# Triangular-inverse levels of the RWKV chunk solve: full-width products, their PSUM banks and the waits between tensor, vector and scalar engines

A Trainium2 kernel in raw Bass, reviewed for correctness before it was run.

## The reference

~~~python
import jax, jax.numpy as jnp
from jax import lax
import numpy as np
D_MODEL = 1024
BATCH = 1
SEQ = 256
DEPTH = 1
PLE_DIM = 256
HEAD_DIM = 64
FOX_HEADS = 8
RWKV_HEADS = 8
FOX_WIDTH = FOX_HEADS * HEAD_DIM
RWKV_WIDTH = RWKV_HEADS * HEAD_DIM
MIX_WIDTH = FOX_WIDTH + RWKV_WIDTH
Q_BLOCK = 128
DECAY_LORA = 64
ICLR_LORA = 64
GATE_LORA = 128
FOX_IN = 4 * FOX_WIDTH + FOX_HEADS
RWKV_IN = 3 * RWKV_WIDTH + DECAY_LORA + ICLR_LORA + GATE_LORA
IN_WIDTH = FOX_IN + RWKV_IN
FOX_SPLIT_IDX = (FOX_WIDTH, 2 * FOX_WIDTH, 3 * FOX_WIDTH, 4 * FOX_WIDTH)
RWKV_SPLIT_IDX = (RWKV_WIDTH, 2 * RWKV_WIDTH, 3 * RWKV_WIDTH,
                  3 * RWKV_WIDTH + DECAY_LORA, 3 * RWKV_WIDTH + DECAY_LORA + ICLR_LORA)
N_EXPERTS = 32
TOP_K = 4
EXPERT_FF = 1024
SWIGLU_LIMIT = 7.0
SWIGLU_ALPHA = 1.702
MOE_BLOCK = 256
NORM_EPS = 1e-6
GN_EPS = 64e-5
kernel_name = "fox_rwkv7_hybrid_moe_ple_block"
def rmsnorm(x, g):
    xf = x.astype(jnp.float32)
    y = xf * lax.rsqrt(jnp.mean(xf * xf, axis=-1, keepdims=True) + NORM_EPS)
    return (y * g.astype(jnp.float32)).astype(x.dtype)
def token_shift(z):
    return jnp.pad(z[:, :-1], ((0, 0), (1, 0), (0, 0)))
def fox_attention(q, k, v, log_f):
    B, S, H, Dh = q.shape
    nblk = S // Q_BLOCK
    c = jnp.cumsum(log_f, axis=1)
    c_keys = c.transpose(0, 2, 1)
    qb = q.reshape(B, nblk, Q_BLOCK, H, Dh).transpose(1, 0, 2, 3, 4)
    cb = c.reshape(B, nblk, Q_BLOCK, H).transpose(1, 0, 3, 2)
    kpos = jnp.arange(S)
    scale = HEAD_DIM ** -0.5
    def block(args):
        i, q_i, c_i = args
        s = jnp.einsum('bqhd,bkhd->bhqk', q_i, k, preferred_element_type=jnp.float32) * scale
        s = s + (c_i[..., :, None] - c_keys[..., None, :])
        qpos = i * Q_BLOCK + jnp.arange(Q_BLOCK)
        s = jnp.where(kpos[None, :] <= qpos[:, None], s, -jnp.inf)
        pr = jax.nn.softmax(s, axis=-1)
        return jnp.einsum('bhqk,bkhd->bqhd', pr.astype(v.dtype), v)
    out = lax.map(block, (jnp.arange(nblk), qb, cb))
    return out.transpose(1, 0, 2, 3, 4).reshape(B, S, H, Dh)
def rwkv7_recurrence(r, w, k, v, a, b):
    B, S, H, N = r.shape
    def step(state, inp):
        r_t, w_t, k_t, v_t, a_t, b_t = inp
        sa = jnp.einsum('bhvk,bhk->bhv', state, a_t)
        state = (state * w_t[:, :, None, :] + sa[..., None] * b_t[:, :, None, :]
                 + v_t[..., None] * k_t[:, :, None, :])
        return state, jnp.einsum('bhvk,bhk->bhv', state, r_t)
    xs = tuple(t.transpose(1, 0, 2, 3) for t in (r, w, k, v, a, b))
    _, y = lax.scan(step, jnp.zeros((B, H, N, N), jnp.float32), xs)
    return y.transpose(1, 0, 2, 3)
def rwkv7_time_mix(z_all, mu, w0, w2, a0, a2, g2, k_k, k_a, r_k, ln_w, ln_b):
    B, S, _ = z_all.shape
    f32 = jnp.float32
    z = (z_all + (token_shift(z_all) - z_all) * mu).astype(f32)
    r, k, v, zw, za, zg = jnp.split(z, RWKV_SPLIT_IDX, axis=-1)
    w_log = -jax.nn.softplus(-(w0.astype(f32) + jnp.tanh(zw) @ w2.astype(f32))) - 0.5
    decay = jnp.exp(-jnp.exp(w_log))
    a = jax.nn.sigmoid(a0.astype(f32) + za @ a2.astype(f32))
    g = jax.nn.sigmoid(zg) @ g2.astype(f32)
    heads = lambda t: t.reshape(B, S, RWKV_HEADS, HEAD_DIM)
    kk = heads(k * k_k.astype(f32))
    kk = kk / jnp.maximum(jnp.sqrt(jnp.sum(kk * kk, axis=-1, keepdims=True)), 1e-12)
    k = k * (1.0 + (a - 1.0) * k_a.astype(f32))
    rh, kh, vh, ah = heads(r), heads(k), heads(v), heads(a)
    y = rwkv7_recurrence(rh, heads(decay), kh, vh, -kk, kk * ah)
    mean = jnp.mean(y, axis=-1, keepdims=True)
    var = jnp.mean(jnp.square(y - mean), axis=-1, keepdims=True)
    y = ((y - mean) * lax.rsqrt(var + GN_EPS)).reshape(B, S, RWKV_WIDTH)
    y = y * ln_w.astype(f32) + ln_b.astype(f32)
    bonus = jnp.sum(rh * kh * r_k.astype(f32), axis=-1, keepdims=True) * vh
    y = (y + bonus.reshape(B, S, RWKV_WIDTH)) * g
    return y.astype(z_all.dtype)
def moe_ffn(h, w_router, b_router, w_gu, b_gu, w_down, b_down):
    B, S, D = h.shape
    xt = h.reshape(-1, D)
    N = xt.shape[0]
    NK = N * TOP_K
    logits = (xt @ w_router).astype(jnp.float32) + b_router.astype(jnp.float32)
    top_val, top_idx = lax.top_k(logits, TOP_K)
    gates = jax.nn.softmax(top_val, axis=-1)
    flat_e = top_idx.reshape(-1)
    flat_tok = jnp.arange(NK) // TOP_K
    order = jnp.argsort(flat_e)
    e_sorted, tok_sorted, g_sorted = flat_e[order], flat_tok[order], gates.reshape(-1)[order]
    counts = jnp.bincount(flat_e, length=N_EXPERTS)
    group_start = jnp.cumsum(counts) - counts
    padded = ((counts + MOE_BLOCK - 1) // MOE_BLOCK) * MOE_BLOCK
    pad_end = jnp.cumsum(padded)
    pad_start = pad_end - padded
    dest = pad_start[e_sorted] + (jnp.arange(NK) - group_start[e_sorted])
    n_blocks = -(-NK // MOE_BLOCK) + N_EXPERTS
    P = n_blocks * MOE_BLOCK
    pad_tok = jnp.full((P,), N, jnp.int32).at[dest].set(tok_sorted.astype(jnp.int32))
    pad_gate = jnp.zeros((P,), jnp.float32).at[dest].set(g_sorted)
    block_e = jnp.clip(jnp.searchsorted(pad_end, jnp.arange(n_blocks) * MOE_BLOCK, side='right'),
                       0, N_EXPERTS - 1)
    def expert_block(args):
        idx, gt, e = args
        xb = jnp.take(xt, idx, axis=0, mode='fill', fill_value=0)
        hh = (xb @ w_gu[e] + b_gu[e]).astype(jnp.float32)
        glu = jnp.minimum(hh[:, :EXPERT_FF], SWIGLU_LIMIT)
        lin = jnp.clip(hh[:, EXPERT_FF:], -SWIGLU_LIMIT, SWIGLU_LIMIT)
        act = (glu * jax.nn.sigmoid(SWIGLU_ALPHA * glu) * (lin + 1.0)).astype(xt.dtype)
        return (act @ w_down[e] + b_down[e]).astype(jnp.float32) * gt[:, None]
    y_pad = lax.map(expert_block, (pad_tok.reshape(n_blocks, MOE_BLOCK),
                                   pad_gate.reshape(n_blocks, MOE_BLOCK), block_e))
    out = jnp.zeros((N, D), jnp.float32).at[pad_tok].add(y_pad.reshape(P, D), mode='drop')
    return out.astype(h.dtype).reshape(B, S, D)
def setup_inputs(seed: int = 0) -> dict:
    key = jax.random.key(seed)
    ks = iter(jax.random.split(key, 40))
    L = DEPTH
    f32 = jnp.float32
    def nrm(shape, scale):
        return jax.random.normal(next(ks), shape, f32) * scale
    def gain(shape):
        return 1.0 + nrm(shape, 0.05)
    def unif(shape, lo, hi):
        return jax.random.uniform(next(ks), shape, f32, minval=lo, maxval=hi)
    return {
        "x": nrm((BATCH, SEQ, D_MODEL), 1.0),
        "p": nrm((DEPTH, BATCH, SEQ, PLE_DIM), 1.0),
        "mix_norm": gain((L, D_MODEL)),
        "w_in": nrm((L, D_MODEL, IN_WIDTH), D_MODEL ** -0.5),
        "fox_f_bias": unif((L, FOX_HEADS), 1.0, 5.0),
        "fox_q_norm": gain((L, HEAD_DIM)),
        "fox_k_norm": gain((L, HEAD_DIM)),
        "rwkv_mu": unif((L, RWKV_IN), 0.0, 1.0),
        "rwkv_w0": unif((L, RWKV_WIDTH), -6.5, -1.5),
        "rwkv_w2": nrm((L, DECAY_LORA, RWKV_WIDTH), 0.1),
        "rwkv_a0": nrm((L, RWKV_WIDTH), 0.1),
        "rwkv_a2": nrm((L, ICLR_LORA, RWKV_WIDTH), 0.1),
        "rwkv_g2": nrm((L, GATE_LORA, RWKV_WIDTH), GATE_LORA ** -0.5),
        "rwkv_k_k": 0.85 + nrm((L, RWKV_WIDTH), 0.02),
        "rwkv_k_a": 1.0 + nrm((L, RWKV_WIDTH), 0.02),
        "rwkv_r_k": nrm((L, RWKV_HEADS, HEAD_DIM), 0.1),
        "rwkv_ln_w": gain((L, RWKV_WIDTH)),
        "rwkv_ln_b": nrm((L, RWKV_WIDTH), 0.01),
        "w_out": nrm((L, MIX_WIDTH, D_MODEL), MIX_WIDTH ** -0.5),
        "moe_norm": gain((L, D_MODEL)),
        "w_router": nrm((L, D_MODEL, N_EXPERTS), D_MODEL ** -0.5),
        "b_router": nrm((L, N_EXPERTS), 0.01),
        "w_gu": nrm((L, N_EXPERTS, D_MODEL, 2 * EXPERT_FF), D_MODEL ** -0.5),
        "b_gu": nrm((L, N_EXPERTS, 2 * EXPERT_FF), 0.01),
        "w_down": nrm((L, N_EXPERTS, EXPERT_FF, D_MODEL), EXPERT_FF ** -0.5),
        "b_down": nrm((L, N_EXPERTS, D_MODEL), 0.01),
        "ple_norm": gain((L, D_MODEL)),
        "w_ple_gate": nrm((L, D_MODEL, D_MODEL), D_MODEL ** -0.5),
        "w_ple_proj": nrm((L, PLE_DIM, D_MODEL), PLE_DIM ** -0.5),
        "final_norm": gain((D_MODEL,)),
    }
def reference(x, p, mix_norm, w_in, fox_f_bias, fox_q_norm, fox_k_norm, rwkv_mu, rwkv_w0, rwkv_w2,
              rwkv_a0, rwkv_a2, rwkv_g2, rwkv_k_k, rwkv_k_a, rwkv_r_k, rwkv_ln_w, rwkv_ln_b, w_out,
              moe_norm, w_router, b_router, w_gu, b_gu, w_down, b_down, ple_norm, w_ple_gate,
              w_ple_proj, final_norm):
    B, S, _ = x.shape
    for i in range(DEPTH):
        h = rmsnorm(x, mix_norm[i])
        z = h @ w_in[i]
        z_fox, z_rwkv = z[..., :FOX_IN], z[..., FOX_IN:]
        fq, fk, fv, fog, ff = jnp.split(z_fox, FOX_SPLIT_IDX, axis=-1)
        hd = lambda t: t.reshape(B, S, FOX_HEADS, HEAD_DIM)
        q = rmsnorm(hd(fq), fox_q_norm[i])
        k = rmsnorm(hd(fk), fox_k_norm[i])
        log_f = jax.nn.log_sigmoid(ff.astype(jnp.float32) + fox_f_bias[i].astype(jnp.float32))
        fox_out = fox_attention(q, k, hd(fv), log_f).reshape(B, S, FOX_WIDTH) * jax.nn.sigmoid(fog)
        rwkv_out = rwkv7_time_mix(z_rwkv, rwkv_mu[i], rwkv_w0[i], rwkv_w2[i], rwkv_a0[i], rwkv_a2[i],
                                  rwkv_g2[i], rwkv_k_k[i], rwkv_k_a[i], rwkv_r_k[i],
                                  rwkv_ln_w[i], rwkv_ln_b[i])
        x = x + jnp.concatenate([fox_out, rwkv_out], axis=-1) @ w_out[i]
        x = x + moe_ffn(rmsnorm(x, moe_norm[i]), w_router[i], b_router[i], w_gu[i], b_gu[i],
                        w_down[i], b_down[i])
        gate = jax.nn.sigmoid(rmsnorm(x, ple_norm[i]) @ w_ple_gate[i])
        x = x + gate * (p[i] @ w_ple_proj[i])
    return rmsnorm(x, final_norm)
_drawn_inputs = setup_inputs
def setup_inputs(seed=0):
    import zlib
    import numpy as np
    out = dict(_drawn_inputs(seed))
    spreads = {}
    factors = {'fox_q_norm': 3.666,
     'fox_k_norm': 3.784,
     'rwkv_k_k': 2.892,
     'rwkv_ln_b': 4.426,
     'b_gu': 8.0,
     'b_down': 8.0,
     'ple_norm': 6.95}
    for name, (base, spread) in spreads.items():
        noise = np.random.default_rng([zlib.crc32(name.encode()), seed]).standard_normal(out[name].shape)
        drawn = base * np.exp(spread * noise) if base else spread * noise
        out[name] = __import__('jax').numpy.asarray(drawn.astype(out[name].dtype))
    for name, factor in factors.items():
        out[name] = (out[name] * factor).astype(out[name].dtype)
    return out
~~~

## The kernel before

This version passed the check below.

Parts that the change does not touch are left out, as marked.

~~~python
from contextlib import ExitStack
import concourse.bass as bass
from concourse import mybir
F32 = mybir.dt.float32
F16 = mybir.dt.float16
I32 = mybir.dt.int32
ALU = mybir.AluOpType
ACT = mybir.ActivationFunctionType
AX = mybir.AxisListType
P = 128
D = 1024
SEQ = 256
TB = SEQ // P
KD = D // P
PLE = 256
HD = 64
NHEAD = 8
NJ = NHEAD * HD // P
CH = 64
NC = SEQ // CH
NE = 32
TOPK = 4
FF = 1024
KF = FF // P
LIMIT = 7.0
SALPHA = 1.702
EPS = 1e-6
GN_EPS = 64e-5
DECAY = 0.6065306597126334
SLOTS = 64
NCH = SEQ // SLOTS
NITEM = NE + SEQ * TOPK // SLOTS
IW = NITEM + 1
NSLOT = 6
PW = 512
FAR = 1000.0
PLACE = (8, 9, 0, 1, 2, 10, 3, 6, 11, 7, 4, 5, 12, 13, 14)
NEXTRA = 3
NHALF = 7
PAD = -3.0e38
FOXW, RW0 = NHEAD * HD, 4 * NHEAD * HD + NHEAD
ZP = [(RW0 + 3 * FOXW, 256), (RW0 + FOXW, PW), (RW0, PW), (RW0 + 2 * FOXW, PW),
      (0, PW), (FOXW, PW), (3 * FOXW, PW), (2 * FOXW, PW)]
Z_PIECE = [0] * 2 + [1] * 4 + [2] * 4 + [3] * 4 + [4] * 4 + [5] * 4 + [6] * 4
NZ = len(Z_PIECE)
N_SHIFT = 14
Z_DONE = [2, 6, 10, 14, 18, 22, 26, NZ + 3]
# ... lines 48 to 53 left out
CONST, NCONST = layout([("blk", P), ("inclT", CH), ("strictT", CH), ("m0", CH)]
                       + [(f"m{k}T", CH) for k in range(6)]
                       + [("eye", CH), ("causal", P), ("reset", SEQ), ("tri", P), ("ones", SEQ),
                          ("iota_s", 2 * SLOTS), ("delta", NHEAD), ("iota_i", IW), ("thr", 1), ("fold", NE), ("fold8", NHEAD), ("eval", P),
                          ("far", P)])
PARAM, NPARAM = layout([("mix", KD), ("moe", KD), ("ple", KD), ("mu", N_SHIFT), ("w0", NJ), ("a0", NJ), ("k_k", NJ),
                        ("k_a", NJ), ("r_k", NJ), ("ln_w", NJ), ("ln_b", NJ), ("qn", 1), ("kn", 1), ("fb", 1), ("ident", P)])
NPAIR = NHEAD // 2
LEVELS = range(1, 6)
ASIDE = ("zh", "qsq", "ffa", "fc", "qn", "kn", "ffe", "qexp", "kexp", "fg")
MIX_ORDER = [("z", 18), ("z", 19), ("ma", 0), ("z", 20), ("aa", 0), ("z", 21), ("z", 22),
# ... lines 65 to 72 left out
PE_STEPS = ([f"hT{k}" for k in range(KD)] + ["z0", "z1"] + [f"z{n}" for n in range(2, 7)] + ["uwua"]
# ... lines 74 to 77 left out
ON_VECTOR = {"ma": ["at"], "aa": ["aa", "mq1", "cen"], "qsq": ["qsq"], "ffa": ["ffabs"], "fc": ["fc"],
             "qn": ["qn", "ksqf"], "kn": ["kn"]}
ON_SCALAR = {"qss": ["qln"], "kss": ["kln"], "qexp": ["qrs"], "kexp": ["krs"],
             "ff": ["ffh"], "ffe": ["ffe", "ffl"], "fg": ["fg"]}
mixv, mixa = [], []
for kind, n in MIX_ORDER:
# ... lines 84 to 87 left out
    elif kind == "q":
        mixv += [f"mq{n + 1}"] * (n < 5) + {3: ["mks"], 5: ["mki"]}.get(n, [])
        mixa += [f"q{n}"] + {1: ["kp"], 2: ["vp"], 4: ["bp"]}.get(n, [])
    elif kind in ("t", "tt"):
        mixv += [f"t{n}"] * (kind == "t") + [f"tt{n}"]
# ... lines 93 to 106 left out
DVE_STEPS = (["init", "hn0", "hn1"] + [f"hT{k}" for k in range(0, KD, 2)]
# ... lines 108 to 111 left out
ACT_STEPS = (["ssq0", "rstd0", "ssq1", "rstd1"] + [f"hT{k}" for k in range(1, KD, 2)]
# ... lines 113 to 115 left out
def fox_rwkv7_moe_ple(nc, t, out):
    with ExitStack() as ctx:
        def sb(name, shape, dt=F32):
            return ctx.enter_context(nc.sbuf_tensor(name, shape, dt))
        def sem(name):
            return ctx.enter_context(nc.semaphore(name))
        PS = ctx.enter_context(nc.psum_tensor("PS", [P, 8, 512], F32))
        PSF = PS[:, :, :].rearrange("p b n -> p (b n)")
# ... lines 124 to 128 left out
        B = sb("B", [P, 15, D])
        FG = sb("FG", [P, NJ, SEQ])
        FV = sb("FV", [P, TB, FOXW])
        rz = sb("rz", [P, 4, SEQ + 4])
        LZ = sb("LZ", [P, 2, SEQ])
        lora = sb("lora", [P, 2 * FOXW])
        wff = sb("wff", [P, KD, NHEAD])
        wr = sb("wr", [P, KD, NE])
        brt = sb("brt", [P, NE])
        S = sb("S", [P, 2, NJ * HD])
        XU = sb("XU", [P, 2, NJ * HD])
        WC = sb("WC", [P, NJ * NC])
        col = sb("col", [P, 32])
        epsc = sb("epsc", [P, 4])
        stash = sb("stash", [P, 9 * PW])
        EI = sb("EI", [1, 64], I32)
        RI = sb("RI", [P, IW, TB])
        GI = sb("GI", [P, IW, TB])
        bT = FG[:, 0:2, :].rearrange("p a b -> p (a b)")
        def c_(name):
            return con[:, CONST[name][0]:CONST[name][1]]
        def p_(name, i=0):
            a = PARAM[name][0] + i
            return prm[:, a:a + 1]
        ident = prm[:, PARAM["ident"][0]:PARAM["ident"][1]]
        def flat(i):
            return B[:, PLACE[i], :]
        def b4(i):
            return flat(i).rearrange("p (j t) -> p j t", j=NJ)
        def b16(i):
            return flat(i).rearrange("p (g c) -> p g c", g=NJ * NC)
        def q_at(k):
            return 13 if k < 5 else 4
        def level_half(i, k, bit):
            return b16(i).rearrange("p g (a s b) -> p g a s b", s=2, b=1 << k)[:, :, :, bit, :]
        def bank(b, w=512):
            return PS[:, b, 0:w]
        def banks16(b):
            return PSF[:, b * 512:b * 512 + 1024].rearrange("p (g c) -> p g c", g=16)
        def two(b):
            return PSF[:, b * 512:b * 512 + 1024]
        xs = xq[:, :].rearrange("p (b d) -> p b d", b=TB)
        QT = xq[:, 0:D].rearrange("p (j t) -> p j t", j=NJ)
        KT = xq[:, D:2 * D].rearrange("p (j t) -> p j t", j=NJ)
        scale_x = [B[:, PLACE[b], 0:P] for b in range(TB)]
        AR = B[:, PLACE[10]:PLACE[10] + 2, :].rearrange("p a n -> p (a n)").rearrange("p (g s c) -> p g s c", g=16, s=2)
        rzf = rz[:, :, :].rearrange("p a b -> p (a b)")[:, 0:1024]
        att = [a[:, 0:768].rearrange("p (h n) -> p h n", h=2) for a in (rzf, lora)]
        attT = flat(1)[:, 0:768]
        mixT = hT
        PP = B[:, 12, :].rearrange("p (b n) -> p b n", b=TB)
        extra = [B[:, 4 * a:4 * a + 4, :].rearrange("p a n -> p (a n)") for a in range(NEXTRA)]
        h2T = B[:, 12:14, :].rearrange("p a n -> p (a n)").rearrange("p (k t) -> p k t", k=KD)
        wgate = ring[:, 3:5, :]
        gfin = ring[:, 5, 0:D]
        gate, junk = ring[:, 0, 0:2 * D], ring[:, 1, :]
        wproj0 = hT[:, :, :].rearrange("p a b -> p (a b)")[:, 0:2 * PW].rearrange("p (k n) -> p k n", k=2)
        wproj1 = B[:, 13, 0:PW], B[:, 13, PW:2 * PW]
        centre = XU[:, 0, 0:CH]
        pTt = XU[:, :, :].rearrange("p a n -> p (a n)").rearrange("p (k t) -> p k t", k=2)
        ht2 = hT[:, :, :].rearrange("p a b -> p (a b)")
        dead = CONST["blk"][0]
        bdn = con[:, dead:dead + PW]
        early = (B[:, 13, 0:PW], B[:, 13, PW:2 * PW], LZ[:, :, :].rearrange("p a b -> p (a b)"),
                 con[:, dead + PW:dead + 2 * PW], FG[:, 2:4, :].rearrange("p a b -> p (a b)"), stash[:, 8 * PW:9 * PW])
        kept = stash[:, 0:8 * PW]
        NEARLY, KEPT_ITEM = len(early), 17
# ... lines 196 to 202 left out
        PM = rzf[:, 0:TB * SLOTS].rearrange("p (b t) -> p b t", b=TB)
        PG = rzf[:, 128:128 + 2 * TB * SLOTS].rearrange("p (b t) -> p b t", b=TB)
        GTs = rzf[:, 512:768]
        LT = [rzf[:, 512 + b * P:512 + (b + 1) * P] for b in range(TB)]
        OHB = rzf[:, 768:768 + SLOTS]
        ysb = B[:, 14, 0:512]
        Xg = B[:, 14, 512:1024]
        LG = S[:, 1, 0:72].rearrange("p (b e) -> p b e", b=TB)
        LGR = S[:, 1, 72:144].rearrange("p (b e) -> p b e", b=TB)
        TOP = S[:, 1, 144:160].rearrange("p (b n) -> p b n", b=TB)
        CK = LZ[:, :, :].rearrange("p a b -> p (a b)")[:, 0:3 * P]
        SCORES = (6, 0, 6, 0)
        STATE_X, STATE_U, STATE_D, STATE_Y = (4 * 512 + SEQ * n for n in (0, 1, 0, 2))
        R = S[:, 0, :].rearrange("p (s e) -> p s e", e=NE)
        RR = aT.rearrange("p (s e) -> p s e", e=NE)
        RRT, GRT = lora[:, 0:SEQ], lora[:, SEQ:2 * SEQ]
        SEL4 = lora[:, 2 * SEQ:3 * SEQ].rearrange("p (b n) -> p b n", b=TB)
        OH = lora[:, 768:768 + IW]
        EF = lora[:, 848:848 + IW]
# ... lines 222 to 268 left out
        TPE_STEPS = ["s0", "s1", "pl1", "t00", "t01", "t10", "gate0", "t11", "gate1", "gate2", "gate3", "gate4"]
        TDVE_STEPS = ["x300", "x301", "hT00", "x310", "x311", "hT10", "half0", "half1",
                      "gp0", "x40", "gp1", "x41", "part0", "out00", "out01", "gp2", "x42", "gp3", "x43", "gain10", "sum1", "part1",
                      "gp4", "x44", "sq4", "out11"]
        TACT_STEPS = ["hT01", "sq00", "sq01", "ln0", "rstd0", "hT11", "sq10", "sq11", "ln1", "rstd1", "gate0", "sq0",
# ... lines 274 to 285 left out
        def _(sp):
# ... lines 287 to 362 left out
            EARLY = 4
# ... lines 364 to 423 left out
        def _(pe):
# ... lines 425 to 483 left out
            fin(mm, "uwua")
            for n in range(7, 10):
                z(n)
            pe.wait_ge(s_act, act_at["swaa"])
            for j in range(NJ):
                mm = pe.matmul(PS[:, 4 + j // 2, (j % 2) * SEQ:(j % 2 + 1) * SEQ],
                               lora[:, FOXW + j * P:FOXW + (j + 1) * P], LZ[:, 1, :], start=True, stop=True)
            fin(mm, "g")
            pe.wait_ge(s_dve, dve_at["ksq"])
            pe.wait_ge(s_in, 16)
            sums(6, b4(7), "ssk")
            def half(h2):
                return slice(64 * h2, 64 * h2 + 64)
            def per_head(*products, n=CH):
                for g in range(16):
                    for b0, lhs, rhs, turned in products:
                        for h2 in range(2):
                            f = PSF[half(h2 ^ turned), b0 * 512 + g * n:b0 * 512 + (g + 1) * n]
                            mm = pe.matmul(f, lhs(half(h2), g), rhs(half(h2), g), start=True, stop=True)
                return mm
            def eye(rows, g):
                return prm[rows, PARAM["ident"][0] + rows.start:PARAM["ident"][0] + rows.stop]
            def centred(rows, g):
                return centre[rows, :]
            def blocks(i):
                return lambda rows, g: b16(i)[rows, g, :]
            for n in range(10, 18):
                z(n)
            pe.wait_ge(s_dve, dve_at["bprod"])
            pe.wait_ge(s_act, act_at["nk"])
            sums(6, b4(7), "bn")
            def columns(i, k, bit):
                return lambda rows, g: level_half(i, k, bit)[rows, g]
            def ar(s):
                return lambda rows, g: AR[rows, g, s, :]
            def masked(rows, g):
                return lora[rows, g * CH:(g + 1) * CH]
            def matrices(kind):
                if kind == "ma":
                    pe.wait_ge(s_act, act_at["g"])
                    pe.wait_ge(s_dve, dve_at["tildes"])
                    fin(per_head((4, blocks(4), ar(0), 1), (6, blocks(4), ar(1), 0)), "ma0")
                elif kind == "aa":
                    pe.wait_ge(s_dve, dve_at["at"])
                    fin(per_head((4, ar(0), blocks(4), 1), (6, blocks(4), ar(0), 0)), "aa0")
                elif kind == "ff":
                    pe.wait_ge(s_act, act_at[f"z{NZ}"])
                    fin(pe.matmul(PS[0:NHEAD, z_bank(NZ), SEQ:2 * SEQ], c_("fold8"), ff4, start=True, stop=True), "ff0")
                elif kind == "qss":
                    pe.wait_ge(s_dve, dve_at["qsq"])
                    pe.wait_ge(s_act, act_at["z21"])
                    sums(0, rzf.rearrange("p (j t) -> p j t", j=NJ), "qss0")
                elif kind == "kss":
                    pe.wait_ge(s_dve, dve_at["ksqf"])
                    pe.wait_ge(s_dve, dve_at["mks"])
                    sums(2, rzf.rearrange("p (j t) -> p j t", j=NJ), "kss0")
            def level(kind, k):
                if kind == "q":
                    pe.wait_ge(s_dve, dve_at[f"mq{k}"])
                    if k > 1:
                        pe.wait_ge(s_dve, dve_at[f"tt{k - 1}"])
                    beside = ()
                    if k == 1:
                        beside = ((4, blocks(1), eye, 0),)
                    elif k == 2:
                        pe.wait_ge(s_act, act_at["ffh"])
                        pe.wait_ge(s_dve, dve_at["cen"])
                        beside = ((2, blocks(2), centred, 0),)
                    elif k == 3:
                        pe.wait_ge(s_act, act_at["vp"])
                        beside = ((2, blocks(1), ar(0), 0),)
                    elif k == 4:
                        pe.wait_ge(s_act, act_at["kp"])
                        beside = ((4, blocks(4), eye, 0),)
                    elif k == 5:
                        pe.wait_ge(s_act, act_at[f"z{NZ - 1}"])
                        beside = ((0, blocks(1), ar(1), 0),)
                    fin(per_head((6, masked, blocks(8), 1), *beside), f"q{k}")
                elif kind == "t":
                    pe.wait_ge(s_act, act_at[f"q{k}"])
                    fin(per_head((6, blocks(14), columns(q_at(k), k, 0), 1), (7, blocks(q_at(k)), columns(14, k, 1), 0), n=CH // 2), f"t{k}")
                else:
                    pe.wait_ge(s_act, act_at[f"q{k}"])
                    fin(per_head((7, blocks(q_at(k)), columns(14, k, 1), 0), n=CH // 2), f"tt{k}")
            def heads(kind, j):
                both = [(2 * j + h2, slice(64 * h2, 64 * h2 + 64)) for h2 in range(2)]
                if kind == "sc":
                    b0 = SCORES[j]
                    if j == 0:
                        pe.wait_ge(s_dve, dve_at["fc"])
                        pe.wait_ge(s_dve, dve_at["kn"])
                        pe.wait_ge(s_act, act_at["q5"])
                    elif j == 1:
                        pe.wait_ge(s_dve, dve_at["mki"])
                    for h2, (h, rows) in enumerate(both):
                        r = slice(rows.start, rows.start + 8)
                        a = CONST["delta"][0] + h
                        pe.matmul(PS[:, b0 + h2, 0:3 * P], con[r, a:a + 1].to_broadcast([8, P]), CK[r, :],
                                  start=True, stop=False, skip_group_check=True)
                    for b in range(TB):
                        for h2, (h, rows) in enumerate(both):
                            n = (b + 1) * P
                            mm = pe.matmul(PS[:, b0 + h2, b * P:b * P + n], QT[rows, j, b * P:(b + 1) * P], KT[rows, j, 0:n],
                                           start=False, stop=True, skip_group_check=True)
                elif kind == "pt":
                    pe.wait_ge(s_dve, dve_at[f"pr{j}"])
                    if j == 0:
                        pe.wait_ge(s_act, act_at[f"z{NZ + 1}"])
                        pe.wait_ge(s_act, act_at[f"z{NZ + 2}"])
                    else:
                        pe.wait_ge(s_dve, dve_at[f"o{j - 1}"])
                    for h2 in range(2):
                        for i in range(3):
                            a = 3 * h2 + i
                            mm = pe.transpose(PSF[:, 1024 + a * P:1024 + (a + 1) * P], att[j % 2][:, h2, i * P:(i + 1) * P], ident)
# ... lines 599 to 606 left out
            def state(kind, c):
# ... lines 608 to 616 left out
                def blk_(i):
                    return lambda rows, g, j: b16(i)[rows, g, :]
                def of(x, s):
                    return lambda rows, g, j: x[rows, s, j * 64:(j + 1) * 64]
                def ar_(s):
                    return lambda rows, g, j: AR[rows, g, s, :]
                if kind == "x":
                    if c == 0:
# ... lines 625 to 808 left out
            def half_of(T):
                return lambda k: T[:, k % 4 * P + k // 4 * SLOTS:k % 4 * P + k // 4 * SLOTS + SLOTS]
            x_of, act_of = half_of(xT), half_of(aT)
            def item(i, odd, first=False, last=False, kept_item=False, behind=False):
# ... lines 813 to 917 left out
        def _(act):
# ... lines 919 to 975 left out
            act.wait_ge(s_dve, dve_at["kmax"])
            link(act.activation(flat(7), flat(7), ACT.Ln, scale=2.0 ** 30))
            fin(act.activation(flat(7), flat(7), ACT.Exp, scale=-0.5, bias=epsc[:, 2:3]), "nk")
            act.wait_ge(s_dve, dve_at["scan"])
            act.activation(flat(3), flat(3), ACT.Exp, scale=-DECAY)
            act.activation(flat(9), flat(8), ACT.Exp, scale=-DECAY)
            fin(act.activation(flat(8), flat(8), ACT.Exp, scale=DECAY), "exps")
            pe_done("g")
            fin(act.activation(flat(5), two(4), ACT.Copy), "g")
            for n in range(10, 18):
                z(n)
# ... lines 987 to 989 left out
            for kind, n in MIX_ORDER:
# ... lines 991 to 1005 left out
                elif kind in ("qss", "kss"):
                    pe_done(f"{kind}0")
                    fin(act.activation(rzf, two(0 if kind == "qss" else 2), ACT.Ln, bias=eps, scale=1.0 / HD), f"{kind[0]}ln")
                elif kind in ("qexp", "kexp"):
                    act.preload_act_table_set("exp_and_others")
                    act.wait_ge(s_act, act_at[f"{kind[0]}ln"])
                    fin(act.activation(rzf, rzf, ACT.Exp, scale=-0.5), f"{kind[0]}rs")
                elif kind == "q":
                    pe_done(f"q{n}")
                    fin(act.activation(flat(q_at(n)), two(6), ACT.Copy), f"q{n}")
                    if n == 1:
                        fin(act.activation(flat(7), two(4), ACT.Copy), "kp")
                    elif n == 2:
                        fin(act.activation(flat(3), two(2), ACT.Copy), "vp")
                    elif n == 4:
                        fin(act.activation(flat(6), two(4), ACT.Copy), "bp")
                elif kind == "sc":
                    act.wait_ge(s_dve, dve_at[f"mx{n}"])
# ... lines 1024 to 1038 left out
                elif kind == "y":
                    pe_done(f"y{n}")
                    fin(act.activation(b4(8)[:, :, n * CH:(n + 1) * CH],
                                       PSF[:, STATE_Y:STATE_Y + SEQ].rearrange("p (j t) -> p j t", j=NJ), ACT.Copy), f"y{n}")
            act.preload_act_table_set("natural_log_exp_and_others")
            pe_done("var")
            fin(rsqrt(flat(1), two(6), epsc[:, 1:2]), "gsd")
            def squares_x(b, q):
                act.wait_ge(s_dve, dve_at[f"xo{b}{q}"])
# ... lines 1048 to 1154 left out
        def _(v):
# ... lines 1156 to 1169 left out
            def bc(name, g=16):
                return c_(name).unsqueeze(1).to_broadcast([P, g, CH])
            v.memset(epsc[:, 0:1], EPS)
            v.memset(epsc[:, 1:2], GN_EPS)
# ... lines 1174 to 1183 left out
            def shift(n):
# ... lines 1185 to 1187 left out
                fin(v.scalar_tensor_tensor(out=dst, in0=dst, scalar=p_("mu", n), in1=rz[:, n % 4, 1:SEQ + 1],
                                           op0=ALU.mult, op1=ALU.add), f"sh{n}")
            for n in range(6):
                shift(n)
            for j in range(NJ):
                ins = v.tensor_scalar(b4(6)[:, j, :], b4(1)[:, j, :], p_("k_k", j), None, ALU.mult)
            link(ins)
            fin(tt(flat(7), flat(6), flat(6), ALU.mult), "ksq")
            act_done("swaa")
            v.wait_ge(s_in, 16)
            for j in range(NJ):
                ins = v.tensor_tensor_scan(b4(8)[:, j, :], c_("reset"), b4(3)[:, j, :], 0.0, ALU.mult, ALU.add)
            link(ins)
            fin(tt(flat(3), flat(8), flat(3), ALU.subtract), "scan")
            for n in range(6, 10):
                shift(n)
            pe_done("ssk")
            fin(v.tensor_scalar(flat(7), two(6), 1e-24, None, ALU.max), "kmax")
            act_done("nk")
            fin(tt(flat(6), flat(6), flat(7), ALU.mult), "kk")
            for j in range(NJ):
                ins = v.tensor_scalar(b4(10)[:, j, :], b4(4)[:, j, :], -1.0, p_("k_a", j), ALU.add, ALU.mult)
            link(ins)
            link(v.scalar_tensor_tensor(out=flat(1), in0=flat(10), scalar=1.0, in1=flat(1),
                                        op0=ALU.add, op1=ALU.mult))
            for j in range(NJ):
                ins = v.scalar_tensor_tensor(out=b4(7)[:, j, :], in0=b4(0)[:, j, :], scalar=p_("r_k", j),
                                             in1=b4(1)[:, j, :], op0=ALU.mult, op1=ALU.mult)
            fin(ins, "bprod")
            for n in range(10, 14):
                shift(n)
            act_done("exps")
            tt(AR[:, :, 1, :], b16(0), b16(9), ALU.mult)
            v.scalar_tensor_tensor(out=AR[:, :, 0, :], in0=b16(6), scalar=-1.0, in1=b16(3),
                                   op0=ALU.mult, op1=ALU.mult)
            v.tensor_copy(WC[:, :].unsqueeze(2), b16(9)[:, :, CH - 1:CH])
            tt(flat(1), flat(1), flat(8), ALU.mult)
            link(tt(flat(4), flat(4), flat(6), ALU.mult))
            link(tt(flat(4), flat(4), flat(8), ALU.mult))
            pe_done("bn")
            fin(tt(flat(0), two(6), flat(2), ALU.mult), "tildes")
            def blocks4():
                return PSF[:, 2048:4096].rearrange("p (g s c) -> p g s c", g=16, s=2)
            def normalise(off, name, scale, step):
                link(tt(xq[:, off:off + D], xq[:, off:off + D], rzf, ALU.mult))
                fin(v.tensor_scalar(xq[:, off:off + D], xq[:, off:off + D], p_(name), scale, ALU.mult, ALU.mult), step)
            def mask_level(k):
                if k > 1:
                    pe_done(f"q{k - 1}")
                fin(tt(lora[:, :].rearrange("p (g c) -> p g c", g=16), b16(9), bc(f"m{k}T"), ALU.mult), f"mq{k}")
            def update(i, k, bit, b):
                part = level_half(i, k, bit)
                return tt(part, bank(b).rearrange("p (g a b) -> p g a b", g=16, b=1 << k), part, ALU.add)
            for kind, n in MIX_ORDER:
                if kind == "ffa":
                    act_done("ffh")
                    link(v.tensor_scalar(tmp8[:, 1, :], tmp8[:, 0, :], -1.0, None, ALU.mult))
                    link(tt(tmp8[:, 1, :], tmp8[:, 0, :], tmp8[:, 1, :], ALU.max))
                    fin(v.tensor_scalar(tmp8[:, 2, :], tmp8[:, 0, :], 0.0, None, ALU.min), "ffabs")
                elif kind == "qsq":
                    act_done("z17")
                    fin(tt(rzf, xq[:, 0:D], xq[:, 0:D], ALU.mult), "qsq")
                elif kind == "fc":
                    act_done("ffl")
                    link(tt(tmp8[:, 0, :], tmp8[:, 1, :], tmp8[:, 2, :], ALU.subtract))
                    link(v.tensor_tensor_scan(CK[0:8, P:3 * P], c_("ones")[0:8, :], tmp8[:, 0, :], 0.0, ALU.mult, ALU.add))
                    link(v.tensor_copy(CK[0:8, 0:P], CK[0:8, P:2 * P]))
                    fin(v.tensor_copy(CK[64:72, :], CK[0:8, :]), "fc")
                elif kind == "qn":
                    act_done("qrs")
                    normalise(0, "qn", HD ** -0.5, "qn")
                    fin(tt(rzf, xq[:, D:2 * D], xq[:, D:2 * D], ALU.mult), "ksqf")
                elif kind == "kn":
                    act_done("krs")
                    normalise(D, "kn", 1.0, "kn")
                elif kind == "ma":
                    pe_done("ma0")
                    tt(b16(9), banks16(4), bc("strictT"), ALU.mult)
                    fin(tt(b16(12), banks16(6), bc("inclT"), ALU.mult), "at")
                elif kind == "aa":
                    pe_done("aa0")
                    tt(b16(8), banks16(4), bc("m0"), ALU.mult)
                    link(tt(b16(14), banks16(6), bc("m0T"), ALU.mult))
                    tt(b16(8), b16(8), bc("eye"), ALU.add)
                    fin(tt(b16(14), b16(14), bc("eye"), ALU.add), "aa")
                    mask_level(1)
                    fin(v.tensor_scalar(centre, c_("eye"), 1.0 / HD, None, ALU.subtract), "cen")
                elif kind == "q":
                    if n < 5:
                        mask_level(n + 1)
                    if n == 3:
                        fin(tt(b16(2), banks16(2), bc("strictT"), ALU.mult), "mks")
                    elif n == 5:
                        pe_done("q5")
                        fin(tt(b16(13), banks16(0), bc("inclT"), ALU.mult), "mki")
                elif kind in ("t", "tt"):
                    pe_done(f"{kind}{n}")
                    if kind == "t":
                        fin(update(8, n, 0, 6), f"t{n}")
                    fin(update(14, n, 1, 7), f"tt{n}")
                elif kind == "sc":
                    pe_done(f"sc{n}")
                    b0, m = SCORES[n], 16 * (n % 2)
                    both = PS[:, b0:b0 + 2, 0:3 * P]
                    diagonal = both.rearrange("p h (s n) -> p h s n", s=3)[:, :, 0:3:2, :]
                    link(tt(diagonal, diagonal, c_("causal").unsqueeze(1).unsqueeze(1).to_broadcast([P, 2, 2, P]), ALU.add))
                    v.tensor_reduce(col[:, m:m + 2], both[:, :, 0:P], AX.X, ALU.max, negate=True)
                    fin(v.tensor_reduce(col[:, m + 2:m + 4], both[:, :, P:3 * P], AX.X, ALU.max, negate=True), f"mx{n}")
                elif kind == "pt":
                    act_done(f"p{n}")
                    a, u = att[n % 2], 16 * (n % 2) + 4
                    link(v.reciprocal(col[:, u:u + 4], col[:, u:u + 4]))
                    tt(a[:, :, 0:P], a[:, :, 0:P], col[:, u:u + 2].unsqueeze(2).to_broadcast([P, 2, P]), ALU.mult)
                    fin(tt(a[:, :, P:3 * P], a[:, :, P:3 * P], col[:, u + 2:u + 4].unsqueeze(2).to_broadcast([P, 2, 2 * P]),
                           ALU.mult), f"pr{n}")
                elif kind == "o":
                    pe_done(f"o{n}")
                    act_done("fg")
                    fin(v.scalar_tensor_tensor(out=mixT[:, n, :], in0=FG[:, n, :], scalar=1.0, in1=PS[:, 3, SEQ:2 * SEQ],
                                               op0=ALU.add, op1=ALU.mult), f"o{n}")
                elif kind == "u":
                    pe_done(f"u{n}")
                    fin(v.tensor_copy(XU[:, 1, :], PSF[:, STATE_U:STATE_U + SEQ]), f"u{n}")
                elif kind == "d":
                    pe_done(f"d{n}")
                    if n:
                        pe_done(f"y{n - 1}")
                    link(tt(S[:, (n + 1) % 2, :], PSF[:, STATE_D:STATE_D + SEQ], S[:, n % 2, :], ALU.add))
                    nxt = S[:, (n + 1) % 2, :].rearrange("p (j n) -> p j n", j=NJ)
                    w = WC[:, :].rearrange("p (j c) -> p j c", j=NJ)[:, :, n:n + 1].to_broadcast([P, NJ, HD])
                    fin(tt(nxt, nxt, w, ALU.mult), f"s{n}")
# ... lines 1319 to 1322 left out
            act_done(f"y{NC - 1}")
            fin(tt(flat(1), flat(8), flat(8), ALU.mult), "vsq")
            act_done("gsd")
            link(tt(flat(8), flat(8), flat(1), ALU.mult))
            for j in range(NJ):
                ins = v.tensor_scalar(b4(8)[:, j, :], b4(8)[:, j, :], p_("ln_w", j), p_("ln_b", j), ALU.mult, ALU.add)
            link(ins)
            link(tt(flat(8), flat(8), flat(0), ALU.add))
            fin(tt(mixT[:, NJ:2 * NJ, :], b4(8), b4(5), ALU.mult), "mix")
            v.wait_ge(s_x2, 16)
            def add_mix(b, q):
                pe_done(f"xo{b}{q}")
                dst = xs[:, b, q * 512:(q + 1) * 512]
                fin(tt(dst, bank(2 * q + b), dst, ALU.add), f"xo{b}{q}")
            def turned(b, q):
                pe_done(f"T{b}{q}")
                fin(v.tensor_copy(h2T[:, 4 * q:4 * q + 4, b * P:(b + 1) * P],
                                  bank(4 + 2 * b + q).rearrange("p (k t) -> p k t", k=4)), f"T{b}{q}")
            def half_mean(b):
                act_done(f"sq{b}0")
                fin(v.tensor_scalar(col[:, 6 + b:7 + b], col[:, 2 * b:2 * b + 1], 1.0 / D, EPS, ALU.mult, ALU.add), f"half{b}")
            SEL, EX, RT = R[:, 2:4, :], R[:, 4:6, :], R[:, 6:8, :]
            def choose(b):
                act_done(f"rx{b}")
                pe_done(f"lg{b}")
                link(v.scalar_tensor_tensor(out=LG[:, b, 0:NE], in0=PS[:, b, P:P + NE], scalar=col[:, 4 + b:5 + b], in1=brt[:, :],
                                            op0=ALU.mult, op1=ALU.add))
                link(v.max(TOP[:, b, :], LG[:, b, 0:NE]))
                link(v.memset(TOP[:, b, TOPK:8], PAD))
# ... lines 1352 to 1386 left out
            fin(v.scalar_tensor_tensor(out=RT, in0=PS[:, 4, 0:2 * NE].rearrange("p (b e) -> p b e", b=TB), scalar=FAR,
                                       in1=SEL, op0=ALU.add, op1=ALU.mult), "rt")
            for b in range(TB):
                ins = v.tensor_scalar(PM[:, b, :], c_("iota_s")[:, 0:SLOTS], RT[:, b, 0:1], col[:, 4 + b:5 + b],
# ... lines 1391 to 1395 left out
            link(tt(EX, EX, SEL, ALU.mult))
            link(v.tensor_reduce(col[:, 14:16], EX, AX.X, ALU.add))
            link(v.reciprocal(col[:, 16:18], col[:, 14:16]))
            for b in range(TB):
# ... lines 1400 to 1407 left out
            for b in range(TB):
                ins = tt(RR[:, 4 * b:4 * b + 4, :], RT[:, b, :].unsqueeze(1).to_broadcast([P, NCH, NE]),
                         c_("far").rearrange("p (c e) -> p c e", c=NCH), ALU.add)
            fin(ins, "rr")
            gathered_turned(1)
# ... lines 1413 to 1417 left out
            def overflow_one_hot():
                pe_done("pos")
                link(v.tensor_copy(col[:, 21:22], PS[:, 0, 0:1]))
                link(v.tensor_scalar(OH, c_("iota_i"), col[:, 21:22], col[:, 20:21], ALU.is_equal, ALU.mult))
                fin(v.tensor_reduce(col[:, 21:22], OH[:, 0:IW - 1].rearrange("p (n two) -> p n two", two=2)[:, :, 0],
                                    AX.X, ALU.add), "oh")
            def overflow_tables():
                pe_done("ei")
# ... lines 1426 to 1428 left out
                v.tensor_copy(EI[0:1, 0:NITEM + 1], PS[0:1, 1, 0:NITEM + 1])
                v.tensor_scalar(EI[0:1, NITEM + 1:NITEM + 2], PS[0:1, 1, NITEM + 1:NITEM + 2], 2.0, -1.0, ALU.mult, ALU.add)
                fin(v.tensor_scalar(EI[0:1, NITEM + 2:NITEM + 3], PS[0:1, 1, NITEM + 1:NITEM + 2], -2.0, None, ALU.add),
                    "tabs")
            def item(i, first=False, last=False):
# ... lines 1434 to 1453 left out
                v.wait_ge(s_vl, i + (base + 1))
                v.scalar_tensor_tensor(out=e_act, in0=e_l, scalar=1.0, in1=e_s, op0=ALU.add, op1=ALU.mult)\
                    .then_inc(s_eact, 1)
                v.wait_ge(s_gtp, i + 1)
# ... lines 1458 to 1472 left out
            def add_experts(b, q):
                v.wait_ge(s_tpe, tpe_at[f"s{b}"])
                dst = xs[:, b, q * PW:(q + 1) * PW]
                fin_t(tt(dst, bank(2 * q + b), dst, ALU.add), f"x3{b}{q}")
            def last_turned(b):
                v.wait_ge(s_tpe, tpe_at[f"t{b}0"])
# ... lines 1479 to 1487 left out
            for b in range(TB):
                v.wait_ge(s_tact, tact_at[f"sq{b}0"])
                fin_t(v.tensor_scalar(col[:, 12 + b:13 + b], col[:, 2 * b:2 * b + 1], 1.0 / D, EPS, ALU.mult, ALU.add), f"half{b}")
            def gated(g, b, c0, c1):
                sig = gate[:, b * D + c0:b * D + c1]
# ... lines 1493 to 1495 left out
                fin_t(tt(sig, p, sig, ALU.mult), f"gp{g}")
                fin_t(tt(xs[:, b, c0:c1], xs[:, b, c0:c1], sig, ALU.add), f"x4{g}")
            def apply_gain(b, q, name):
                dst = xs[:, b, q * PW:(q + 1) * PW]
# ... lines 1500 to 1506 left out
            v.wait_ge(s_tact, tact_at["sq0"])
            fin_t(v.tensor_scalar(col[:, 18:19], col[:, 20:21], 1.0 / D, EPS, ALU.mult, ALU.add), "part0")
            v.wait_ge(s_gf, 16)
            v.wait_ge(s_tact, tact_at["rstdA"])
# ... lines 1511 to 1516 left out
            v.wait_ge(s_tact, tact_at["sq3"])
            fin_t(tt(col[:, 19:20], col[:, 22:23], col[:, 23:24], ALU.add), "sum1")
            fin_t(v.tensor_scalar(col[:, 19:20], col[:, 19:20], 1.0 / D, EPS, ALU.mult, ALU.add), "part1")
            gated(4, 1, 768, 1024)
            last = xs[:, 1, 768:1024]
# ... lines 1522 to 1525 left out
def constants(np):
# ... lines 1527 to 1529 left out
    p, f = np.arange(P)[:, None], np.arange(P)[None, :]
    s, t = (p % CH), np.arange(CH)[None, :]
    put("blk", p // HD == f // HD)
    put("inclT", s <= t)
# ... lines 1534 to 1538 left out
    put("causal", np.where(f <= p, 0.0, -1e30))
    put("reset", np.broadcast_to(np.arange(SEQ)[None, :] % CH != 0, (P, SEQ)))
    put("tri", p < f)
    put("ones", 1.0)
# ... lines 1543 to 1553 left out
def kernel(**inputs):
# ... lines 1555 to 1566 left out
    R_, K_, V_, L_ = mu[0:512], mu[512:1024], mu[1024:1536], mu[1536:1792]
    prm = np.zeros((P, NPARAM), np.float32)
    for name, w in [("mix", cols(a["mix_norm"][0])), ("moe", cols(a["moe_norm"][0])), ("ple", cols(a["ple_norm"][0])),
# ... lines 1570 to 1573 left out
                    ("qn", np.tile(a["fox_q_norm"][0], 2)[:, None]), ("kn", np.tile(a["fox_k_norm"][0], 2)[:, None])]:
# ... lines 1575 to 1595 left out
    for name, w in host.items():
        w = np.ascontiguousarray(w)
        arrays[f"in_{name}"] = w
        t[name] = nc.dram_tensor(f"in_{name}", w.shape, mybir.dt.from_np(w.dtype), kind="ExternalInput").ap()
    out = nc.dram_tensor("out_0", (SEQ, D), F32, kind="ExternalOutput").ap()
# ... lines 1601 to 1604 left out
~~~

## The change

Each doubling level of the chunk inverse now multiplies and adds whole 64-column blocks instead of the strided half that changes at that level, so every operand and PSUM access is contiguous. The extra columns are zero by the level masks, so the result stays the same. The update of T now takes banks 6 and 7 and the update of its transpose moves to banks 4 and 5. The next `q` product then needs only the first update (`t{k-1}`) and can overlap the second (`tt{k-1}`).

~~~diff
--- before.py
+++ after.py
@@ -158,10 +158,8 @@
         def b16(i):
             return flat(i).rearrange("p (g c) -> p g c", g=NJ * NC)
         def q_at(k):
             return 13 if k < 5 else 4
-        def level_half(i, k, bit):
-            return b16(i).rearrange("p g (a s b) -> p g a s b", s=2, b=1 << k)[:, :, :, bit, :]
         def bank(b, w=512):
             return PS[:, b, 0:w]
         def banks16(b):
             return PSF[:, b * 512:b * 512 + 1024].rearrange("p (g c) -> p g c", g=16)
@@ -511,10 +509,8 @@
                 z(n)
             pe.wait_ge(s_dve, dve_at["bprod"])
             pe.wait_ge(s_act, act_at["nk"])
             sums(6, b4(7), "bn")
-            def columns(i, k, bit):
-                return lambda rows, g: level_half(i, k, bit)[rows, g]
             def ar(s):
                 return lambda rows, g: AR[rows, g, s, :]
             def masked(rows, g):
                 return lora[rows, g * CH:(g + 1) * CH]
@@ -540,9 +536,9 @@
             def level(kind, k):
                 if kind == "q":
                     pe.wait_ge(s_dve, dve_at[f"mq{k}"])
                     if k > 1:
-                        pe.wait_ge(s_dve, dve_at[f"tt{k - 1}"])
+                        pe.wait_ge(s_dve, dve_at[f"t{k - 1}"])
                     beside = ()
                     if k == 1:
                         beside = ((4, blocks(1), eye, 0),)
                     elif k == 2:
@@ -560,12 +556,17 @@
                         beside = ((0, blocks(1), ar(1), 0),)
                     fin(per_head((6, masked, blocks(8), 1), *beside), f"q{k}")
                 elif kind == "t":
                     pe.wait_ge(s_act, act_at[f"q{k}"])
-                    fin(per_head((6, blocks(14), columns(q_at(k), k, 0), 1), (7, blocks(q_at(k)), columns(14, k, 1), 0), n=CH // 2), f"t{k}")
+                    if k > 1:
+                        pe.wait_ge(s_dve, dve_at[f"tt{k - 1}"])
+                    else:
+                        pe.wait_ge(s_act, act_at["kp"])
+                    fin(per_head((6, blocks(14), blocks(q_at(k)), 1), (4, blocks(q_at(k)), blocks(14), 0)), f"t{k}")
                 else:
                     pe.wait_ge(s_act, act_at[f"q{k}"])
-                    fin(per_head((7, blocks(q_at(k)), columns(14, k, 1), 0), n=CH // 2), f"tt{k}")
+                    pe.wait_ge(s_dve, dve_at[f"tt{k - 1}"])
+                    fin(per_head((4, blocks(q_at(k)), blocks(14), 0)), f"tt{k}")
             def heads(kind, j):
                 both = [(2 * j + h2, slice(64 * h2, 64 * h2 + 64)) for h2 in range(2)]
                 if kind == "sc":
                     b0 = SCORES[j]
@@ -1234,11 +1235,8 @@
             def mask_level(k):
                 if k > 1:
                     pe_done(f"q{k - 1}")
                 fin(tt(lora[:, :].rearrange("p (g c) -> p g c", g=16), b16(9), bc(f"m{k}T"), ALU.mult), f"mq{k}")
-            def update(i, k, bit, b):
-                part = level_half(i, k, bit)
-                return tt(part, bank(b).rearrange("p (g a b) -> p g a b", g=16, b=1 << k), part, ALU.add)
             for kind, n in MIX_ORDER:
                 if kind == "ffa":
                     act_done("ffh")
                     link(v.tensor_scalar(tmp8[:, 1, :], tmp8[:, 0, :], -1.0, None, ALU.mult))
@@ -1282,10 +1280,10 @@
                         fin(tt(b16(13), banks16(0), bc("inclT"), ALU.mult), "mki")
                 elif kind in ("t", "tt"):
                     pe_done(f"{kind}{n}")
                     if kind == "t":
-                        fin(update(8, n, 0, 6), f"t{n}")
-                    fin(update(14, n, 1, 7), f"tt{n}")
+                        fin(tt(flat(8), two(6), flat(8), ALU.add), f"t{n}")
+                    fin(tt(flat(14), two(4), flat(14), ALU.add), f"tt{n}")
                 elif kind == "sc":
                     pe_done(f"sc{n}")
                     b0, m = SCORES[n], 16 * (n % 2)
                     both = PS[:, b0:b0 + 2, 0:3 * P]
~~~

## The check

The check is the build for the chip, then a run in the instruction-level simulator with its race detector on. The run must end, and the outputs must be finite and agree with the reference within bounds. The ways it can end:

A. it passes
B. a data race: two accesses to the same memory (SBUF, PSUM or DRAM) that nothing orders, a PSUM bank conflict among them
C. a semaphore race: a wait that different increments can meet, or an increment or clear that is not ordered with a wait and can change what the wait sees
D. deadlock or hang: instructions wait on each other for ever, whether the build finds the cycle, the simulator stops, or the run times out
E. NaN or inf turns up in an output or on the way
F. wrong values: finite, but they differ from the reference by more than the check allows
G. a read of memory that was never written or still holds another tile's data, or an access out of bounds
H. the build refuses the kernel: no space, an operand or instruction that the hardware rules do not allow, or a check of the builder such as low-precision accumulation
I. the chip stops the program with an error

## The review, before the run

**Algebra: safe.** `q{k}` is the masked level times T. T (`flat(8)`) is exactly block diagonal, because it is built from `m0` masks plus `eye`. The columns that `level_half` used to skip therefore receive exact zeros. The partition halves still match: `q` is turned against 8, `t` turns back to 8, and `tt` stays in the half of 14.

**Shapes: safe.** With `n=CH`, 16 groups of 64 columns fill 1024 fp32, so `b0=6` covers banks 6 and 7 and `b0=4` covers banks 4 and 5. No single matmul crosses a bank. `two(6)`, `two(4)`, `flat(8)` and `flat(14)` are all [128, 1024]. Each vector add has one PSUM input, and its in-place access is element for element.

**Banks 6 and 7: safe through the levels.** `q{k}` waits for `t{k-1}`, the last reader of `two(6)`. `t{k}` waits for ACT `q{k}`, which has copied `two(6)` out.

**SBUF operands: safe.**
- `flat(8)` is final for `q{k}` after `t{k-1}`.
- Within the levels `flat(14)` is read only in `t`/`tt`, which from level 2 on wait for `tt{k-1}`.
- `flat(13)` is rewritten by ACT after `pe_done(q{k})`, later than the `t{k-1}` matmuls that read it.
- `lora` is rewritten after `pe_done(f"q{k - 1}")`.

**Banks 4 and 5: the doubtful place.** They were free for the side products of `q1` and `q4`. They now also carry every transpose update.

- **Level 1.** `q1` writes bank 4 through `(4, blocks(1), eye, 0)` and ACT reads it for `kp`. `t1` waits for `act_at["kp"]`. Closed.
- **Levels 2 and 3.** `q2` and `q3` use banks 2, 3, 6 and 7. `t2` and `t3` wait for `tt1` and `tt2`, the last readers of banks 4 and 5. Closed.
- **Level 4, `q4` against `tt3`.** `q4` has `beside = ((4, blocks(4), eye, 0),)`, so it writes banks 4 and 5. Its shown waits are `mq4`, `t3` and ACT `kp`. DVE order is `mq4` (with q3), then `t3`, then `tt3`. `tt3` is `tt(flat(14), two(4), flat(14), ALU.add)`, which reads banks 4 and 5. Reaching `t3`'s count says nothing about `tt3`. The old code waited for `tt{k-1}` here. At about 1 ns per element, `tt3` runs for about 1 µs just as `q4` is released.
- **Level 4, `t4` against `bp`.** ACT finishes `q4` first and then copies `two(4)` into `flat(6)` as `bp`. `t4` waits for ACT `q4` and DVE `tt3`, neither of which covers `bp`. Its `(4, blocks(q_at(k)), blocks(14), 0)` then overwrites banks 4 and 5 while ACT reads them. Level 1 has the matching wait (`kp`); level 4 has none.
- **Level 5.** `tt5` waits for ACT `q5`, which follows `bp`, and for `tt4`. Closed. The first state product also lands at `STATE_X`, in bank 4, and now needs `tt5` to have been read. Its wait lies in lines left out.

Both level-4 pairs put TensorE writes beside another engine's read of the same bank and quadrants. The Trainium skill's PSUM page calls that a collision, and here it is also an unordered write after read on the same bytes.

An unseen step of `MIX_ORDER` between `t3` and `q4`, such as `kss` waiting for `ksqf`, could close the first pair by chance. A different step between `q4` and `t4`, waiting on something after `bp`, would be needed for the second. Both being present is unlikely.

**Deadlock: not seen.** The new waits name earlier steps. `tt{k-1}` precedes `t{k}` on DVE, and `kp` needs only `q1`. The step names and the one-count-per-`fin` order are unchanged.

**Other outcomes.** No new unwritten memory is read, no operand rule is broken and no value can become non-finite by the algebra. If the overlap were not reported, `bp` or the T-transpose update could take wrong data.

Least trust: the level-4 use of banks 4 and 5, namely `q4`'s `beside` and `t4`'s second product.

A 8%, B 84%, C 1%, D 1%, E 1%, F 4%, G 0.5%, H 0.3%, I 0.2%.

Forecast: B.

## The result

The version failed with a data race.

~~~text
PsumBankConflict: PSUM bank conflict (core 0): PE WRITE(PS) and the earlier DVE READ(PS) both use PSUM bank 4, partitions 0-31, and nothing orders them: the earlier instruction is DVE instruction #96 and engine PE is only synchronized with DVE instructions through #95. Two engines may not access one 2048-byte PSUM bank within the same 32-partition quadrant at the same time, reads included and whether or not their bytes overlap (here partitions 0-127 on DVE and 0-63 on PE): the bank is one single-ported RAM per partition and the hardware does not arbitrate. On trn2 the NEFF runs to completion and NRT reports TRAINIUM_NC_ERROR_TYPE_PSUM_COLLISION (NRT_EXEC_COMPLETED_WITH_ERR, code 1004), a colliding read can return corrupted data and a colliding Activation or DVE write is mostly dropped; measured for every pairing of a PE write, an Activation read or write and a DVE read or write in one block, clean across quadrants and across banks. Order the two with a semaphore wait, or put them on different banks. (neuron-cc's scheduler fences such pairs, in a pass concourse does not run; Tile serializes the accesses to each PSUM bank.)
Prior Instruction I-4209 : DVE TensorTensor wait:S[vector_steps_done]>=45 out=[dt.float32@B_set+14336:[[15360, 128], [1, 1024]]] in=[dt.float32@PS_set+2048:[[4096, 128], [1, 1024]], dt.float32@B_set+14336:[[15360, 128], [1, 1024]]] op=AluOpType.add  update:S[vector_steps_done]++1
Current Instruction I-1709 :  PE Matmult out=[dt.float32@PS_set+2048:[[4096, 64], [1, 64]]] in=[dt.float32@prm_set+69:[[197, 64], [1, 64]], dt.float32@B_set+2048:[[15360, 64], [1, 64]]] start_tensor_calc=True stop_tensor_calc=True tile_size=(64, 64) tile_position=(0, 0) 
~~~

## The repair

A later version passed the same check. Against the failing version:

~~~diff
--- before.py
+++ after.py
@@ -544,29 +544,32 @@
                     elif k == 2:
                         pe.wait_ge(s_act, act_at["ffh"])
                         pe.wait_ge(s_dve, dve_at["cen"])
                         beside = ((2, blocks(2), centred, 0),)
                     elif k == 3:
                         pe.wait_ge(s_act, act_at["vp"])
                         beside = ((2, blocks(1), ar(0), 0),)
                     elif k == 4:
                         pe.wait_ge(s_act, act_at["kp"])
+                        pe.wait_ge(s_dve, dve_at["tt3"])
                         beside = ((4, blocks(4), eye, 0),)
                     elif k == 5:
                         pe.wait_ge(s_act, act_at[f"z{NZ - 1}"])
                         beside = ((0, blocks(1), ar(1), 0),)
                     fin(per_head((6, masked, blocks(8), 1), *beside), f"q{k}")
                 elif kind == "t":
                     pe.wait_ge(s_act, act_at[f"q{k}"])
                     if k > 1:
                         pe.wait_ge(s_dve, dve_at[f"tt{k - 1}"])
                     else:
                         pe.wait_ge(s_act, act_at["kp"])
+                    if k == 4:
+                        pe.wait_ge(s_act, act_at["bp"])
                     fin(per_head((6, blocks(14), blocks(q_at(k)), 1), (4, blocks(q_at(k)), blocks(14), 0)), f"t{k}")
                 else:
                     pe.wait_ge(s_act, act_at[f"q{k}"])
                     pe.wait_ge(s_dve, dve_at[f"tt{k - 1}"])
                     fin(per_head((4, blocks(q_at(k)), blocks(14), 0)), f"tt{k}")
             def heads(kind, j):
                 both = [(2 * j + h2, slice(64 * h2, 64 * h2 + 64)) for h2 in range(2)]
                 if kind == "sc":
                     b0 = SCORES[j]
~~~

## Which parts matter

Each of these was run through the same check:

- only the part of the repair at lines 553 to 553 (from `beside = ((4, blocks(4), eye, 0),)`) of the failing version: failed with a data race ("PsumBankConflict: PSUM bank conflict (core 0): PE WRITE(PS) and the earlier Activation READ(PS) both use PSUM bank 4, partitions 0-31, and nothing orders them: the earlier instruction is Activation instruction #64 and engine PE is only synchronized with Activation instructions through #63. Two engines may not access one 2048-byte PSUM bank within the same 32-partition quadrant at the same time, reads included and whether or not their bytes overlap (here partitions 0-127 on Activation and 0-63 on PE): the bank is one single-ported RAM per partition and th")
- only the part of the repair at lines 564 to 564 (from `fin(per_head((6, blocks(14), blocks(q_at(k)), 1), (4, blocks(q_at(k)),`) of the failing version: failed with a data race, as before

## Why

**What changed.** The old `t` and `tt` products were half width (`n=CH // 2`), so 16 groups of 32 columns fitted one bank each, 6 and 7. The new products are 64 columns wide and take two banks each. The update of T now takes banks 6 and 7. The update of the transpose moves to banks 4 and 5, where the vector engine now reads it with `fin(tt(flat(14), two(4), flat(14), ALU.add), f"tt{n}")`.

In the same change, `q{k}` stops waiting for `tt{k-1}` and waits for `t{k-1}` instead. That is enough for the main product, which writes banks 6 and 7. It is not enough where `q{k}` has a side product in banks 4 and 5. Two levels have one, 1 and 4, and level 1 has no earlier `tt`. Level 4 is the place that breaks.

**The reported pair.**
1. The DVE instruction reads `PS_set+2048`, which is 2048/512 = bank 4, and `B_set+14336`, which is 14·1024. `PLACE[14]` is 14, so this is the `tt` add on `flat(14)`.
2. The matmul reads `B_set+2048`, slot 2. `PLACE[4]` is 2, so this is `blocks(4)`. The other operand, `prm_set+69`, is the start of `ident`: the columns of `PARAM` before it add up to 69. The pair is `beside = ((4, blocks(4), eye, 0),)`, which only `q4` has.
3. On DVE, `t3` is followed at once by `tt3`. The tensor engine goes on after `t3`. The message fits: it is synchronised through #95, and the unordered read is #96. `tt1` and `tt2` are already waited for by `t2` and `t3`, so the add is `tt3`.

The first side matmul of `q4` therefore overwrites the transpose update of level 3 while DVE may still be reading it.

**The second pair.** After `q4` the scalar engine copies `two(6)` out as `q4`, then `two(4)` into `flat(6)` as `bp`. `t4` waits for ACT `q4` and DVE `tt3`, and its second product writes banks 4 and 5. Nothing holds it until `bp` has read them. At level 1 the author's code has the counterpart, `pe.wait_ge(s_act, act_at["kp"])`; level 4 had none.

**What the runs decide.** With only the wait for `tt3` in `q4`, the check fails with a PE write against an Activation read of bank 4, synchronised through #63 with the read at #64. That fits the two ACT copies in a row. The message as printed does not name the matmul, but the full repair passes, and its other part adds a wait only in `t4` and only for `bp`. With only that second part, the check still fails with a data race, as before. So both parts are needed, and there is nothing else in the repair.

**Cure or silence.** Both waits order the reader's completion before the overwrite. They are a cure, not a way around the detector. The overlap is given up at level 4 only; as far as the printed waits go, `q2`, `q3` and `q5` can still run beside the previous `tt`, because their side products lie in banks 2, 3, 0 and 1.

**What is not settled.** `MIX_ORDER` and the helper `fin` are partly or wholly left out, so the instruction numbers are matched by code order rather than counted. Whether the failing version would also have given wrong numbers was not run.

## On a chip

Harmful wherever the accesses overlap in time: the Trainium skill's PSUM page records that a tensor-engine write overlapping another engine's read of the same bank and quadrant ends with an error status and mostly wrong data in the reader. By the code both pairs also touch the same bytes, so even without a collision `tt3` or `bp` could take the newer products. Whether the accesses overlap in time on a chip was not run.

## The review in hindsight

The forecast was right, and both races were named with the right instructions. What decided it was listing every writer and reader of banks 4 and 5 level by level, rather than checking only the new products against each other. That brought up the side product of `q4`, and then the sentence "Reaching `t3`'s count says nothing about `tt3`." The tool's #95 and #96 fit exactly that gap.

Comparing level 4 with level 1, where a wait for `kp` stands, gave the second race; the run with only the `tt3` wait confirms a conflict with an Activation read.

The review left open that a hidden step of `MIX_ORDER` could close the first pair by chance. The run shows that none did. No real flaw in the steps it took.

## What to carry to other kernels

When a result moves to other PSUM banks, list every other user of those banks, side products included, and find for each reader the wait that holds the next writer. When a wait is relaxed to an earlier step, check everything the waiting block reads and writes, not only its main product: here the wait for `t3` covered banks 6 and 7 but not banks 4 and 5. In an unrolled sequence check each trip on its own, since one trip may carry extra work, and expect a second race behind the first one reported.
